# A change to a kernel

A Trainium2 kernel in raw Bass. Each change is traced through the code before it is run; then its result is given, and at the end why.

## The inputs

From the reference program:

~~~python
D_MODEL = 1024
BATCH = 1
SEQ = 512
DEPTH = 1
CHUNK = 64
Q_BLOCK = 128
POOL_WIDTH = D_MODEL // 2
POOL_WINDOWS = (2, 4, 8, 16)
N_POOL_GROUPS = len(POOL_WINDOWS)
POOL_GROUP = POOL_WIDTH // N_POOL_GROUPS
SB_HEAD_DIM = 64
SB_HEADS = (D_MODEL // 2) // SB_HEAD_DIM
SB_WIDTH = SB_HEADS * SB_HEAD_DIM
IN_WIDTH = POOL_WIDTH + 3 * SB_WIDTH
N_BRANCHES = 2
D_FF = 4 * D_MODEL
RMS_EPS = 1e-6
DEPTH_2 = 2
N_META = 16
N_A_LAYERS = DEPTH_2 // 2
N_B_LAYERS = DEPTH_2 - N_A_LAYERS
NORM_EPS = 1e-6
GDN_QK_HEADS = 8
GDN_V_HEADS = 16
GDN_DK = 128
GDN_DV = 128
GDN_CONV = 4
GDN_CHUNK = 64
GDN_QK_W = GDN_QK_HEADS * GDN_DK
GDN_V_W = GDN_V_HEADS * GDN_DV
GDN_CONV_W = 2 * GDN_QK_W + GDN_V_W
GDN_IN_W = GDN_CONV_W + GDN_V_W + 2 * GDN_V_HEADS
MLA_HEADS = 16
MLA_NOPE = 128
MLA_ROPE = 64
MLA_V = 128
MLA_Q_RANK = 256
MLA_KV_RANK = 128
MLA_QK = MLA_NOPE + MLA_ROPE
MLA_V_W = MLA_HEADS * MLA_V
MLA_IN_W = MLA_Q_RANK + MLA_V_W
ROPE_THETA = 10000.0
def setup_inputs(seed=0):
    out = dict(first_inputs(seed))
    for name, value in second_inputs(seed + 1).items():
        if name != "x":
            out[name + "_2"] = value
    return out
def setup_inputs(seed=0):
    import zlib
    import numpy as np
    out = dict(_drawn_inputs(seed))
    spreads = {}
    factors = {'pool_scale': 3.732,
     'b_gate': 8.0,
     'g_post_mix': 3.021,
     'g_pre_mlp': 3.278,
     'g_post_mlp': 3.426,
     'pre_norm_2': 2.696,
     'post_norm_2': 3.822,
     'gdn_out_norm_2': 5.064,
     'kv_norm_2': 5.725,
     'kv_latent_norm_2': 5.904,
     'mla_q_latent_norm_2': 8.0}
    for name, (base, spread) in spreads.items():
        noise = np.random.default_rng([zlib.crc32(name.encode()), seed]).standard_normal(out[name].shape)
        drawn = base * np.exp(spread * noise) if base else spread * noise
        out[name] = __import__('jax').numpy.asarray(drawn.astype(out[name].dtype))
    for name, factor in factors.items():
        out[name] = (out[name] * factor).astype(out[name].dtype)
    return out
~~~

## The kernel

This version passes the check below. Parts that the changes do not touch are left out, as marked.

~~~python
import concourse.bass as bass
import numpy as np
from concourse import mybir
from contextlib import ExitStack
F32 = mybir.dt.float32
FR = mybir.dt.float32r
BF16 = mybir.dt.bfloat16
ALU = mybir.AluOpType
ACT = mybir.ActivationFunctionType
AX = mybir.AxisListType
P = 128
D = 1024
KT = D // P
SEQ, META = 512, 16
T = META + SEQ
HALF = T // 2
PW = KT * P
RING = 4
AHEAD = 2
NG = 4
# ... lines 21 to 29 left out
P_BR = P_GATE + 8
P_OUT = P_BR + 8
P_FF = P_OUT + 8
P_GDN = P_FF + 64
# ... lines 34 to 65 left out
LAG = 3
# ... lines 67 to 76 left out
def build(nc, A, out):
    ctx = ExitStack()
    with ctx:
# ... lines 80 to 85 left out
        X = sb("x_res", KT * T)[:].rearrange("p (k t) -> p k t", k=KT)
# ... lines 87 to 113 left out
        HS = sb("h_split", 2 * KT * T, FR)[:].rearrange("p (h k t) -> p h k t", h=2, k=KT)
# ... lines 115 to 120 left out
        tiny = sb("tiny", 16)
        F = sb("work", 9408)
# ... lines 123 to 131 left out
        PS = ctx.enter_context(nc.psum_tensor("ps", [P, 8, 512], F32))
# ... lines 133 to 137 left out
        N1 = norm_scratch(F, 6208, SEQ)
# ... lines 139 to 166 left out
        mixf = F[:, 0:4096].rearrange("p (k t) -> p k t", k=KT)
# ... lines 168 to 231 left out
        def sem(name):
            if name not in sems:
                sems[name] = ctx.enter_context(nc.semaphore(name))
            return sems[name]
        landed = [sem(f"landed{i}") for i in range(RING)]
        hi_ready = sem("hi_ready")
        lo_ready = sem("lo_ready")
        used = sem("panel_used")
        def mat(i, n=P):
            return mats[0:n, i, 0:n]
        def col(name, i=0, n=P):
            return cols[0:n, COL[name] + i:COL[name] + i + 1]
        def turn(p, i, length):
            return p if i is None else p + i * length
        def split_high(act, p, i=None, length=0):
            s = p % RING
            rounds = 16 * (p // RING + 1)
            act.wait_ge(landed[s], rounds if i is None else rounds + i * (16 * length // RING))
            if p >= RING:
                act.wait_ge(used, turn(p - RING + 1, i, length))
            act.activation(wsp[:, s, 0, :], raw[:, s, :], ACT.Copy).then_inc(hi_ready, 1)
        def split_low(pool, p, i=None, length=0):
            s = p % RING
            pool.wait_ge(hi_ready, turn(p + 1, i, length))
            pool.tensor_tensor(wsp[:, s, 1, :], raw[:, s, :], wsp[:, s, 0, :].bitcast(F32),
                               ALU.subtract).then_inc(lo_ready, 1)
        def mm3(pe, o, wh, wl, xh, xl, start, stop):
            pe.matmul(o, wh, xh, start=start, stop=False)
            pe.matmul(o, wh, xl, start=False, stop=False)
            return pe.matmul(o, wl, xh, start=False, stop=stop)
# ... lines 262 to 266 left out
        def panel(p, kt):
            s = p % RING
            c = slice(kt * P, (kt + 1) * P)
            return wsp[:, s, 0, c], wsp[:, s, 1, c]
        def tile_512(pe, p, b, x, i=None, length=0, x_ready=None, signal=True):
            pe.wait_ge(lo_ready, turn(p + 1, i, length))
            for kt in range(KT):
                if x_ready is not None:
                    pe.wait_ge(*split_ready(x_ready, kt + 1))
                last = mm3(pe, PS[:, b, :], *panel(p, kt), x[:, 0, kt, META:T], x[:, 1, kt, META:T],
                           kt == 0, kt == KT - 1)
            last.then_inc(used, 1)
        def tile_T(pe, p, b, x, i=None, length=0, x_ready=None):
            pe.wait_ge(lo_ready, turn(p + 1, i, length))
            for kt in range(KT):
                if x_ready is not None:
                    pe.wait_ge(*split_ready(x_ready, kt + 1))
                last = mm3t(pe, b, *panel(p, kt), x, kt, kt == 0, kt == KT - 1)
            last.then_inc(used, 1)
        NORMS = ["n1", "nA", "n2", "nB", "n3", "nC", "n4", "nD"]
# ... lines 287 to 308 stand in the diff
            if kt >= 2:
                act.wait_ge(*squares_read(tag, kt - 2))
            act.activation(N["sq"][kt % 2], src(kt), ACT.Square).then_inc(sem("norm_sq"), 1)
        def norm_squares(act, tag, src, N, ready=None):
# ... lines 313 to 319 stand in the diff
                              ALU.add).then_inc(sem("norm_sum"), 1)
        def norm_sum(dve, tag, N):
            for kt in range(1, KT - 1):
                norm_sum_step(dve, tag, N, kt)
# ... lines 324 to 330 stand in the diff
                                         start=kt == 0, stop=kt == KT - 1)
                    last.then_inc(sem("norm_acc"), 1)
                return
            pe.wait_ge(*squares_read(tag, KT - 2))
            parts = ((b, slice(0, HALF)), (b + 1, slice(HALF, T))) if wide else ((b, slice(0, SEQ)),)
# ... lines 336 to 342 stand in the diff
            last.then_inc(sem("norm_mean"), 1)
        def norm_rsqrt(act, tag, N, wide, b=4, to=None):
# ... lines 345 to 358 stand in the diff
                        dve.wait_ge(*split_ready(tag, kt - 1))
                    dve.scalar_tensor_tensor(out=N["tmp"][kt % 2], in0=src(kt), scalar=col(gain, kt),
# ... lines 361 to 376 stand in the diff
                dve.scalar_tensor_tensor(out=N["tmp"][kt % 2], in0=src(kt), scalar=col(gain, kt),
# ... lines 378 to 384 stand in the diff
        def gained_high(act, tag, kt, dst, src, gain, ready=None):
            if ready is not None:
# ... lines 387 to 398 stand in the diff
        def hs(c):
            return lambda part, kt: HS[:, part, kt, c]
# ... lines 401 to 423 left out
        def sigmoid(act, count, buf, out_ap):
            act.wait_ge(sem("sig_min"), count)
            act.activation(buf, buf, ACT.Ln, bias=1.0).then_inc(sem("sig_ln"), 1)
            act.wait_ge(sem("sig_ln"), count)
            act.activation(out_ap, buf, ACT.Exp, scale=-1.0).then_inc(sem("sigmoid"), 1)
# ... lines 429 to 431 left out
        def joined(ap, l, odd):
            if len(ap.shape) == 2:
                return ap.rearrange("p (q two b) -> p q two b", two=2, b=2 ** l)[:, :, odd, :]
# ... lines 435 to 440 stand in the diff
            for q in range(4):
                sp.dma_start(X[:, 2 * q:2 * q + 2, META:T], A["x"][:, 2 * q:2 * q + 2, :]).then_inc(sem(f"x_in{q}"), 16)
            sp.dma_start(cols[:, :], A["cols"]).then_inc(sem("consts_in"), 16)
            sp.dma_start(mats[:, 0:NEG_TRIL_16, :], A["mats"][:, 0:NEG_TRIL_16, :]).then_inc(sem("consts_in"), 16)
            for p in range(RING):
# ... lines 446 to 448 left out
            sp.dma_start(X[:, :, 0:META], A["meta"]).then_inc(sem("late_in"), 16)
# ... lines 450 to 453 left out
            def refill(p, i=None, length=0):
                sp.wait_ge(lo_ready, turn(p + 1, i, length))
                src = A["w"][p + RING] if i is None else \
                    A["w"][bass.ds(i * length + (p + RING), 1)].rearrange("a p n -> p (a n)")
                sp.dma_start(raw[:, p % RING, :], src).then_inc(landed[p % RING], 16)
# ... lines 459 to 516 left out
            for k in range(KT):
                sp.wait_ge(*added("nD", k))
                sp.dma_start(out[:, k, :], X[:, k, META:T]).then_inc(sem("stored"), 16)
            sp.wait_ge(sem("stored"), 16 * KT)
        @block.gpsimd
        def _(pool):
            for p in range(P_PAIR + AHEAD):
                split_low(pool, p)
# ... lines 525 to 533 stand in the diff
            pool.memset(F[:, 0:KT * T], 0.0).then_inc(sem("acc_zero"), 1)
            def gdn_group(g, first):
                def low(j):
                    p, i, length = gdn_panel(j, g)
                    split_low(pool, p + AHEAD, i, length)
                w, wt = lane(lane_w), lane(lane_wt)
                def eliminate(k):
                    n = BLK - 1 - k
                    tmp = lane_tmp[:, 0:n * k].rearrange("p (i j) -> p i j", j=k)
# ... lines 543 to 548 left out
                    pool.tensor_tensor(below, below, tmp, ALU.subtract).then_inc(sem("g_lane"), 1)
# ... lines 550 to 616 left out
        def _(act):
            act.preload_act_table_set("natural_log_exp_and_others")
            norm_squares(act, "n1", lambda k: X[:, k, REAL], N1, ready=lambda k: (sem(f"x_in{k // 2}"), 16))
# ... lines 620 to 712 left out
            for j in range(8):
# ... lines 714 to 716 left out
                act.wait_ge(used, P_GATE + j + 1)
                act.activation(ge[b], PS[:, b, :], ACT.Exp, scale=-1.0, bias=negb[:, 8 + j:9 + j])\
                   .then_inc(sem("sig_exp"), 1)
                sigmoid(act, 8 + j + 1, ge[b], gates[:, 4 + j, :])
            with act.Fori(0, 2) as i:
                for j in range(4):
                    split_high(act, P_BR + AHEAD + j, i, 4)
# ... lines 724 to 741 stand in the diff
            def ff_round(r, last=False, first=False):
# ... lines 743 to 749 stand in the diff
                    act.wait_ge(sem("ff_relu"), c)
                    act.activation(relu2[b], relu[b], ACT.Square).then_inc(sem("ff_sq"), 1)
                    act.wait_ge(sem("ff_sq"), c)
                    act.activation(Y[:, 0, m, REAL], relu2[b], ACT.Copy).then_inc(sem("ff_hi"), 1)
                for m in range(8):
                    split_high(act, P_FF + AHEAD + 8 + m, r, 16)
# ... lines 756 to 797 left out
            def gdn_group(g, first):
# ... lines 799 to 820 left out
                    act.activation(two(l2r[t % 2]), acc2(6), ACT.Ln, bias=col("eps")).then_inc(sem("l2_ln"), 1)
                    act.wait_ge(sem("l2_ln"), c)
                    act.activation(l2r[t % 2], l2r[t % 2], ACT.Exp, scale=-0.5).then_inc(sem("l2_rs"), 1)
                def decays(c):
# ... lines 825 to 829 left out
                    for h in range(HG):
                        act.activation(e[:, h, :], PS[0:n, DECAY_BANK[c], h * P:h * P + n], ACT.Abs,
                                       scale=1.0 if c else -1.0,
                                       bias=smg[0:n, 2, c, h:h + 1]).then_inc(sem("g_eabs"), 1)
# ... lines 834 to 930 left out
                    act.activation(RO[:, :, 0:n], bank(2, n), ACT.Ln, bias=col("eps")).then_inc(sem("g_oln"), 1)
# ... lines 932 to 977 left out
                norm_square(act, "nC", lambda m: accT[:, m, :], NK, k, lambda m: (sem("g_add"), 8 * NG + m + 1))
# ... lines 979 to 1001 left out
            act.activation(NK["sq"][0], rt[1], ACT.Square).then_inc(sem("lat_act"), 1)
            split_high(act, P_KV + 5)
            act.wait_ge(sem("lat_pe"), 1)
            act.activation(two(rt[0]), acc2(0), ACT.Ln, bias=col("eps")).then_inc(sem("lat_act"), 1)
# ... lines 1006 to 1011 left out
            act.activation(gate_rs, NK["rs"][:, META:T], ACT.Copy).then_inc(sem("lat_act"), 1)
# ... lines 1013 to 1016 left out
            act.activation(qrs, PS[:, 3, :], ACT.Ln, bias=col("eps")).then_inc(sem("lat_act"), 1)
# ... lines 1018 to 1089 left out
            norm_squares(act, "nD", lambda k: accT[:, k, REAL], N2r, ready=lambda k: (sem("m_add"), 8 * NG + k + 1))
            norm_rsqrt(act, "nD", N2r, False, to=PS[:, 7, :])
        @block.vector
        def _(dve):
# ... lines 1094 to 1104 left out
            dve.memset(tiny[:, 9:10], 0.0).then_inc(sem("mix_ev"), 2)
# ... lines 1106 to 1159 left out
            with dve.Fori(0, 4) as i:
# ... lines 1161 to 1179 left out
                for j, b in enumerate((2, 3)):
                    r = slice(64 * j, 64 * j + 64)
                    dve.wait_ge(sem("o_hi"), gst(i, 2, j + 1))
                    dve.tensor_tensor(Y[r, 1, bass.ds(4 + i, 1), REAL].rearrange("p a t -> p (a t)"), PS[r, b, :],
                                      Y[r, 0, bass.ds(4 + i, 1), REAL].rearrange("p a t -> p (a t)").bitcast(F32),
                                      ALU.subtract).then_inc(sem("o_lo"), 1)
# ... lines 1186 to 1189 left out
            for m in range(8):
                b = m % 2
                dve.wait_ge(used, P_BR + m + 1)
# ... lines 1193 to 1196 left out
                dve.wait_ge(sem("br_free"), 2 + m + 1)
                dve.tensor_tensor(br_a[b], br_a[b], br_b[b], ALU.add).then_inc(sem("br_sum"), 1)
# ... lines 1199 to 1229 stand in the diff
                    b, c = m % 2, gst(r, 8, m + 1)
                    dve.wait_ge(used, turn(P_FF + m + 1, r, 16))
                    if m >= 2:
                        dve.wait_ge(sem("ff_sq"), gst(r, 8, m - 1))
                    dve.scalar_tensor_tensor(out=relu[b], in0=PS[:, m % 4, :], scalar=0.0, in1=N1["rs"],
# ... lines 1235 to 1238 left out
                for m in range(8):
                    dve.wait_ge(used, turn(P_FF + 8 + m + 1, r, 16))
                    dve.wait_ge(sem("ff_add"), gst(r, 8, m + 1))
                    dve.tensor_tensor(acc1[:, m, :], acc1[:, m, :], PS[:, m % 4, :], ALU.add)\
                       .then_inc(sem("ff_add"), 1)
# ... lines 1244 to 1283 left out
            def gdn_group(g, first):
# ... lines 1285 to 1480 left out
                def low_y(t):
                    dve.wait_ge(sem("z_hi"), gst(g, 4, t + 1))
                    dve.tensor_tensor(YX[:, 1, t, :], zrow[t], YX[:, 0, t, :].bitcast(F32), ALU.subtract)\
                       .then_inc(sem("z_lo"), 1)
                def add_out(m):
                    if first:
                        return
# ... lines 1488 to 1494 stand in the diff
                copy_z(2)
                for c in range(CHUNKS):
# ... lines 1497 to 1557 left out
                low_y(3)
            gdn_groups(gdn_group)
            for m in range(8):
# ... lines 1561 to 1567 stand in the diff
                if m >= 2:
                    norm_sum_step(dve, "nC", NK, m - 1)
            def low_kv(k):
# ... lines 1571 to 1577 stand in the diff
                dve.scalar_tensor_tensor(out=NK["tmp"][k % 2], in0=accT[:, k, :], scalar=col("post_norm_0", k),
                                         in1=NK["rs"], op0=ALU.mult, op1=ALU.mult)\
# ... lines 1580 to 1586 stand in the diff
                        low_kv(k - 2)
                    low_kv(k - 1)
            low_kv(KT - 1)
            dve.memset(tiny[:, 8:9], 0.0).then_inc(sem("m_add"), 8)
# ... lines 1591 to 1597 stand in the diff
            dve.wait_ge(sem("rows_moved"), 16 + 64 * NG + 16)
            dve.tensor_tensor(two(rk[0]), acc2(2), two(rope[:, 0, :]), ALU.mult).then_inc(sem("lat_dve"), 1)
            dve.tensor_tensor(two(rk[1]), acc2(4), two(rope[:, 1, :]), ALU.mult).then_inc(sem("lat_dve"), 1)
            dve.wait_ge(sem("lat_dve"), 3)
            dve.tensor_tensor(rk[0], rk[0], rk[1], ALU.add).then_inc(sem("lat_dve"), 1)
            dve.wait_ge(sem("lat_dve"), 4)
            dve.tensor_tensor(krope, rk[0], NK["rs"], ALU.mult).then_inc(sem("lat_dve"), 1)
            def scaled_latent(t):
                dve.wait_ge(used, P_KV + 3 + t + 1)
                dve.tensor_tensor(qlat[t], PS[:, 6 + t, :], NK["rs"][:, META:T], ALU.mult).then_inc(sem("lat_dve"), 1)
# ... lines 1608 to 1627 left out
            def mla_group(g, first):
# ... lines 1629 to 1658 left out
                def gate_y(t):
                    dve.wait_ge(sem("z_silu"), gst(g, 4, 16 + t + 1))
                    dve.wait_ge(sem("m_oev"), gst(g, 16, UNITS.index((t, 3 if t % 2 == 0 else 1)) + 1))
                    dve.tensor_tensor(mz[t], QN[:, t, :], mz[t], ALU.mult).then_inc(sem("z_y"), 1)
                def add_out(m):
# ... lines 1664 to 1670 stand in the diff
                for u in range(17):
                    if u < 16:
                        b, i, at = u % 2, UNITS[u][1], gst(g, 16, u + 1)
                        dve.wait_ge(sem("m_s"), at)
                        s_ap = PS[:, 4 + 2 * b, 0:META + P * (i + 1)] if i < 3 else acc2(4 + 2 * b)
                        dve.tensor_reduce(tiny[:, 4 + b:5 + b], s_ap, AX.X if i < 3 else AX.XY, ALU.max)\
# ... lines 1677 to 1712 left out
                low_y(t, 28 + t + 1)
            for m in range(8):
# ... lines 1715 to 1721 stand in the diff
                if m >= 2:
                    norm_sum_step(dve, "nD", N2r, m - 1)
            norm_add(dve, "nD", lambda k: accT[:, k, REAL], "post_norm_1", N2r, REAL, PS[:, 7, :])
        @block.tensor
        def _(pe):
# ... lines 1727 to 1824 left out
            for j in range(8):
                pe.wait_ge(lo_ready, P_BR + j + 1)
# ... lines 1827 to 1829 left out
                for kt in range(KT):
                    last = mm3(pe, PS[:, 2 * ((j + 1) % 2) + kt // 4, :], *panel(P_BR + j, kt),
# ... lines 1832 to 1838 stand in the diff
                    if j == 0:
                        pe.wait_ge(sem("br_lo"), kt + 1)
# ... lines 1841 to 1871 stand in the diff
                        pe.wait_ge(sem("ff_add"), gst(r, 8, m + 5))
                    tile_512(pe, P_FF + m, m % 4, HS, r, 16)
                pe.wait_ge(sem("ff_relu"), gst(r, 8, 8))
                for m in range(8):
                    if m >= 4:
                        pe.wait_ge(sem("ff_add"), gst(r, 8, 8 + m - 3))
                    pe.wait_ge(lo_ready, turn(P_FF + 8 + m + 1, r, 16))
# ... lines 1879 to 1883 left out
                    last.then_inc(used, 1)
# ... lines 1885 to 1907 left out
            def gdn_group(g, first):
                def ready(j):
# ... lines 1910 to 2190 left out
                        last.then_inc(used if m % 2 else sem("out_half"), 1)
                for c in range(CHUNKS):
# ... lines 2193 to 2230 left out
                    if c:
                        pe.wait_ge(sem("g_qd"), later)
                        pe.wait_ge(sem("g_store"), at - 1)
                        for h in range(HG):
                            pe.matmul(quads(4, h, P, n), S[:, h, :], QD[:, h, 0:n], start=h == 0, stop=False,
                                      skip_group_check=True)
# ... lines 2237 to 2254 left out
            pe.wait_ge(sem("g_vb"), CHUNKS * NG)
            pe.wait_ge(sem("g_oln"), CHUNKS * NG)
            for t in range(4):
                pe.wait_ge(lo_ready, P_KV - 4 + t + 1)
                for half in range(2):
                    m = 2 * t + half
                    if m >= 2:
                        pe.wait_ge(sem("g_add"), 8 * NG + m - 1)
                    for kt in range(4):
                        if m == 0:
                            pe.wait_ge(sem("z_lo"), 4 * NG - 4 + kt + 1)
                        last = mm3t(pe, 2 * half, *panel(P_KV - 4 + t, 4 * half + kt), YX, kt, kt == 0, kt == 3)
# ... lines 2267 to 2285 stand in the diff
                last = pe.matmul(PS[:, a, 0:HALF], mat(MEAN_128), NK["sq"][0][:, a * HALF:(a + 1) * HALF],
                                 start=True, stop=True)
            last.then_inc(sem("lat_pe"), 1)
            tile_512(pe, P_KV + 4, 7, HS)
# ... lines 2290 to 2295 left out
            def mla_group(g, first):
                def panel_split(j):
                    p, i, length = mla_panel(j, g)
                    pe.wait_ge(lo_ready, turn(p + 1, i, length))
# ... lines 2300 to 2323 left out
                    last.then_inc(used if m % 2 else sem("out_half"), 1)
# ... lines 2325 to 2441 left out
                    last.then_inc(used if half else sem("out_half"), 1)
            norm_mean(pe, "nD", N2r, False)
def host_layout(inp):
# ... lines 2445 to 2452 left out
    def packed(w):
        t = tiles(w)
        per = KT // t.shape[2]
# ... lines 2456 to 2481 left out
    up = f["kv_w_up_2"].reshape(128, 16, 2, 128)
# ... lines 2483 to 2546 left out
~~~

## The check

Each version is built for the chip and then run in the instruction-level simulator with its race detector on. The run must end, and the outputs must be finite and agree with the reference within bounds. A version can fail by a data race, a semaphore race, a deadlock, NaN or inf, wrong values, a read of memory that it has not written, or a refusal by the build. The simulator fills memory that was never written with NaN and refuses most reads of bytes that still belong to an earlier tile.

## Change 1, to the kernel above

~~~diff
--- before.py
+++ after.py
@@ -287,22 +287,30 @@
         SPLITS = ["n1", "n2", "n3", "n4", "n5"]
         SCALED = ["n1", "n3"]
         ADDS = ["nA", "nB", "nC", "nD"]
-        ON_PE = ["n2", "n3", "n4"]
-        ON_DVE = ["n1", "nA", "nB", "nC", "nD"]
-        def nth(tag, k, per=KT, among=NORMS):
-            return per * among.index(tag) + k
-        def split_ready(tag, k):
-            return sem("norm_lo"), nth(tag, k, among=SPLITS)
+        ON_PE = ["n3", "n4"]
+        ON_DVE = ["n1", "nA", "n2", "nB", "nC", "nD"]
         POOL_ADDS = (3, 5, 7)
         DVE_ADDS = (0, 1, 2, 4, 6)
+        COUNTED = {"norm_sq": (NORMS, KT), "norm_ln": (NORMS, 1), "norm_rs": (NORMS, 1), "norm_acc": (ON_PE, KT),
+                   "norm_sum": (ON_DVE, KT - 2), "norm_mean": (ON_DVE, 1), "norm_branch": (ADDS, KT),
+                   "norm_added": (ADDS, len(DVE_ADDS)), "norm_added_pool": (ADDS, len(POOL_ADDS)),
+                   "norm_hi": (SPLITS, KT), "norm_lo": (SPLITS, KT), "norm_scaled": (SCALED, KT)}
+        MORE = {("norm_sq", "nA"): 4, ("norm_sum", "nA"): 3, ("norm_mean", "nA"): 1, ("norm_ln", "nA"): 1,
+                ("norm_rs", "nA"): 1, ("norm_branch", "nA"): KT, ("norm_added", "nA"): len(DVE_ADDS),
+                ("norm_added_pool", "nA"): len(POOL_ADDS), ("norm_hi", "n2"): KT, ("norm_lo", "n2"): KT}
+        def nth(name, tag, k):
+            tags, per = COUNTED[name]
+            return sum(per + MORE.get((name, t), 0) for t in tags[:tags.index(tag)]) + k
+        def split_ready(tag, k):
+            return sem("norm_lo"), nth("norm_lo", tag, k)
         def added(tag, k):
             if k in POOL_ADDS:
-                return sem("norm_added_pool"), nth(tag, POOL_ADDS.index(k) + 1, len(POOL_ADDS), among=ADDS)
-            return sem("norm_added"), nth(tag, DVE_ADDS.index(k) + 1, len(DVE_ADDS), among=ADDS)
+                return sem("norm_added_pool"), nth("norm_added_pool", tag, POOL_ADDS.index(k) + 1)
+            return sem("norm_added"), nth("norm_added", tag, DVE_ADDS.index(k) + 1)
         def squares_read(tag, k):
             if tag in ON_PE:
-                return sem("norm_acc"), nth(tag, k + 1, among=ON_PE)
-            return sem("norm_sum"), nth(tag, max(1, k), KT - 2, among=ON_DVE)
+                return sem("norm_acc"), nth("norm_acc", tag, k + 1)
+            return sem("norm_sum"), nth("norm_sum", tag, max(1, k))
         def norm_square(act, tag, src, N, kt, ready=None):
             if ready is not None:
                 act.wait_ge(*ready(kt))
@@ -313,7 +321,7 @@
             for kt in range(KT):
                 norm_square(act, tag, src, N, kt, ready)
         def norm_sum_step(dve, tag, N, kt):
-            dve.wait_ge(sem("norm_sq"), nth(tag, kt + 1))
+            dve.wait_ge(sem("norm_sq"), nth("norm_sq", tag, kt + 1))
             if kt > 1:
                 dve.wait_ge(*squares_read(tag, kt - 1))
             dve.tensor_tensor(N["sum"], N["sq"][0] if kt == 1 else N["sum"], N["sq"][kt % 2],
@@ -324,7 +332,7 @@
         def norm_mean(pe, tag, N, wide, b=4, m=MEAN_D):
             if tag in ON_PE:
                 for kt in range(KT):
-                    pe.wait_ge(sem("norm_sq"), nth(tag, kt + 1))
+                    pe.wait_ge(sem("norm_sq"), nth("norm_sq", tag, kt + 1))
                     for a in range(2 if wide else 1):
                         w = HALF if wide else SEQ
                         last = pe.matmul(PS[:, b + a, 0:w], mat(m), N["sq"][kt % 2][:, a * w:(a + 1) * w],
@@ -336,7 +344,7 @@
             for bank_, r in parts:
                 pe.matmul(PS[:, bank_, 0:r.stop - r.start], mat(m), N["sum"][:, r], start=True, stop=False,
                           skip_group_check=True)
-            pe.wait_ge(sem("norm_sq"), nth(tag, KT))
+            pe.wait_ge(sem("norm_sq"), nth("norm_sq", tag, KT))
             for bank_, r in parts:
                 last = pe.matmul(PS[:, bank_, 0:r.stop - r.start], mat(m), N["sq"][(KT - 1) % 2][:, r],
                                  start=False, stop=True, skip_group_check=True)
@@ -345,14 +353,14 @@
             if tag in ON_PE:
                 act.wait_ge(*squares_read(tag, KT - 1))
             else:
-                act.wait_ge(sem("norm_mean"), nth(tag, 1, 1, among=ON_DVE))
+                act.wait_ge(sem("norm_mean"), nth("norm_mean", tag, 1))
             src = acc2(b) if wide else PS[:, b, :]
             dst = two(N["rs"]) if wide else N["rs"]
             act.activation(dst, src, ACT.Ln, bias=col("eps")).then_inc(sem("norm_ln"), 1)
-            act.wait_ge(sem("norm_ln"), nth(tag, 1, 1))
+            act.wait_ge(sem("norm_ln"), nth("norm_ln", tag, 1))
             act.activation(N["rs"] if to is None else to, N["rs"], ACT.Exp, scale=-0.5).then_inc(sem("norm_rs"), 1)
         def norm_apply(dve, tag, src, gain, N, lo_at, need=None):
-            dve.wait_ge(sem("norm_rs"), nth(need or tag, 1, 1))
+            dve.wait_ge(sem("norm_rs"), nth("norm_rs", need or tag, 1))
             for kt in range(KT + 1):
                 if kt < KT:
                     if kt >= 2:
@@ -361,16 +369,16 @@
                                              in1=N["rs"], op0=ALU.mult, op1=ALU.mult)\
                        .then_inc(sem("norm_scaled"), 1)
                 if kt:
-                    dve.wait_ge(sem("norm_hi"), nth(tag, kt, among=SPLITS))
+                    dve.wait_ge(sem("norm_hi"), nth("norm_hi", tag, kt))
                     dve.tensor_tensor(lo_at(1, kt - 1), N["tmp"][(kt - 1) % 2],
                                       lo_at(0, kt - 1).bitcast(F32), ALU.subtract)\
                        .then_inc(sem("norm_lo"), 1)
         def norm_high(act, tag, N, at):
             for kt in range(KT):
-                act.wait_ge(sem("norm_scaled"), nth(tag, kt + 1, among=SCALED))
+                act.wait_ge(sem("norm_scaled"), nth("norm_scaled", tag, kt + 1))
                 act.activation(at(0, kt), N["tmp"][kt % 2], ACT.Copy).then_inc(sem("norm_hi"), 1)
         def norm_add(dve, tag, src, gain, N, c, rs):
-            dve.wait_ge(sem("norm_rs"), nth(tag, 1, 1))
+            dve.wait_ge(sem("norm_rs"), nth("norm_rs", tag, 1))
             for kt in range(KT):
                 if kt >= 2:
                     dve.wait_ge(*added(tag, kt - 2))
@@ -378,7 +386,7 @@
                                          in1=rs, op0=ALU.mult, op1=ALU.mult)\
                    .then_inc(sem("norm_branch"), 1)
                 if kt in DVE_ADDS:
-                    dve.wait_ge(sem("norm_branch"), nth(tag, kt + 1, among=ADDS))
+                    dve.wait_ge(sem("norm_branch"), nth("norm_branch", tag, kt + 1))
                     dve.tensor_tensor(X[:, kt, c], X[:, kt, c], N["tmp"][kt % 2], ALU.add)\
                        .then_inc(sem("norm_added"), 1)
             dve.wait_ge(*added(tag, KT - 1))
@@ -387,12 +395,12 @@
                 act.wait_ge(*ready)
             act.activation(dst, src, ACT.Copy, scale=col(gain, kt)).then_inc(sem("norm_hi"), 1)
         def gained_low(dve, tag, kt, dst, src, gain, hi):
-            dve.wait_ge(sem("norm_hi"), nth(tag, kt + 1, among=SPLITS))
+            dve.wait_ge(sem("norm_hi"), nth("norm_hi", tag, kt + 1))
             dve.scalar_tensor_tensor(out=dst, in0=src, scalar=col(gain, kt), in1=hi.bitcast(F32),
                                      op0=ALU.mult, op1=ALU.subtract).then_inc(sem("norm_lo"), 1)
         def norm_add_odd(pool, tag, N, c):
             for kt in POOL_ADDS:
-                pool.wait_ge(sem("norm_branch"), nth(tag, kt + 1, among=ADDS))
+                pool.wait_ge(sem("norm_branch"), nth("norm_branch", tag, kt + 1))
                 pool.tensor_tensor(X[:, kt, c], X[:, kt, c], N["tmp"][1], ALU.add)\
                     .then_inc(sem("norm_added_pool"), 1)
         REAL, ALL = slice(META, T), slice(0, T)
@@ -435,6 +443,33 @@
             return ap.rearrange("p h (q two b) -> p h q two b", two=2, b=2 ** l)[:, :, :, odd, :]
         def gst(i, n, k):
             return i * n + k
+        MIX_HALVES = (slice(0, SEQ // 2), slice(SEQ // 2, SEQ))
+        MIX_WHOLE = 4
+        MIX_BANKS = (4, 5, 6, 7, 0, 1, 2, 3)
+        def mix_tokens(h):
+            return slice(META + MIX_HALVES[h].start, META + MIX_HALVES[h].stop)
+        def mix_bank(h, j):
+            return PS[:, MIX_BANKS[4 * h + j - MIX_WHOLE], 0:SEQ // 2]
+        def mix_taken(h, j):
+            return sem("mix_ev"), 2 + (j + 1 if j < MIX_WHOLE else j + 4 * h + 1)
+        def mix_sq(h, j):
+            return sem("norm_sq"), nth("norm_sq", "nA", j + 1 if j < MIX_WHOLE else j + 4 * h + 1)
+        def mix_sum(h, j):
+            return sem("norm_sum"), nth("norm_sum", "nA", j if j < MIX_WHOLE else j + 3 * h)
+        def mix_mean(h):
+            return sem("norm_mean"), nth("norm_mean", "nA", h + 1)
+        def mix_root(name, h):
+            return sem(name), nth(name, "nA", h + 1)
+        def mix_branch(h, k):
+            return sem("norm_branch"), nth("norm_branch", "nA", KT * h + k + 1)
+        def mix_added(h, k):
+            if k in POOL_ADDS:
+                return sem("norm_added_pool"), nth("norm_added_pool", "nA", len(POOL_ADDS) * h + POOL_ADDS.index(k) + 1)
+            return sem("norm_added"), nth("norm_added", "nA", len(DVE_ADDS) * h + DVE_ADDS.index(k) + 1)
+        def mix_high(h, k):
+            return sem("norm_hi"), nth("norm_hi", "n2", KT * h + k + 1)
+        def mix_low(h, k):
+            return sem("norm_lo"), nth("norm_lo", "n2", KT * h + k + 1)
         block = ctx.enter_context(nc.Block())
         @block.sync
         def _(sp):
@@ -525,9 +560,21 @@
             with pool.Fori(0, (P_FF - P_PAIR) // RING) as i:
                 for j in range(RING):
                     split_low(pool, P_PAIR + AHEAD + j, i, RING)
-            norm_add_odd(pool, "nA", N1, REAL)
+            def add_mix(h):
+                c = mix_tokens(h)
+                for k in POOL_ADDS:
+                    pool.wait_ge(*mix_branch(h, k))
+                    pool.tensor_tensor(X[:, k, c], X[:, k, c], N1["tmp"][1][:, MIX_HALVES[h]], ALU.add)\
+                        .then_inc(sem("norm_added_pool"), 1)
+            add_mix(0)
+            for j in range(2):
+                split_low(pool, P_FF + AHEAD + j)
+            add_mix(1)
+            pool.wait_ge(*mix_branch(1, KT - 1))
             pool.memset(F[:, 0:KT * SEQ], 0.0).then_inc(sem("acc_zero"), 1)
-            with pool.Fori(0, (P_GDN - P_FF) // RING) as i:
+            for j in range(2, RING):
+                split_low(pool, P_FF + AHEAD + j)
+            with pool.Fori(1, (P_GDN - P_FF) // RING) as i:
                 for j in range(RING):
                     split_low(pool, P_FF + AHEAD + j, i, RING)
             norm_add_odd(pool, "nB", N1, REAL)
@@ -724,18 +771,51 @@
                     act.wait_ge(sem("br_sum"), gst(i, 4, j + 1))
                     act.activation(HS[:, 0, bass.ds(4 * i + j, 1), REAL].rearrange("p a t -> p (a t)"),
                                    br_a[j % 2], ACT.Copy).then_inc(sem("br_hi"), 1)
-            def square_mix(m):
-                norm_square(act, "nA", lambda k: mixf[:, k, :], N1, m, lambda k: (sem("mix_ev"), 2 + k + 1))
-            for m in range(8):
-                split_high(act, P_OUT + AHEAD + m)
-                if m:
-                    square_mix(m - 1)
-            square_mix(7)
-            norm_rsqrt(act, "nA", N1, False)
+            def square_mix(h, j):
+                r = slice(0, SEQ) if j < MIX_WHOLE else MIX_HALVES[h]
+                act.wait_ge(*mix_taken(h, j))
+                if j >= 2:
+                    act.wait_ge(*mix_sum(h, max(1, j - 2)))
+                act.activation(N1["sq"][j % 2][:, r], mixf[:, j, r], ACT.Square).then_inc(sem("norm_sq"), 1)
+            def root_mix(h):
+                r = MIX_HALVES[h]
+                act.wait_ge(*mix_mean(h))
+                act.activation(N1["rs"][:, r], PS[:, 4 + h, 0:SEQ // 2], ACT.Ln, bias=col("eps"))\
+                   .then_inc(sem("norm_ln"), 1)
+                act.wait_ge(*mix_root("norm_ln", h))
+                act.activation(N1["rs"][:, r], N1["rs"][:, r], ACT.Exp, scale=-0.5).then_inc(sem("norm_rs"), 1)
+            def high_ff(h, k):
+                c = mix_tokens(h)
+                act.wait_ge(*mix_added(h, k))
+                act.activation(HS[:, 0, k, c], X[:, k, c], ACT.Copy, scale=col("g_pre_mlp", k))\
+                   .then_inc(sem("norm_hi"), 1)
+            split_high(act, P_OUT + AHEAD)
+            for j in range(MIX_WHOLE):
+                split_high(act, P_OUT + AHEAD + 1 + j)
+                square_mix(0, j)
+            split_high(act, P_OUT + AHEAD + MIX_WHOLE + 1)
+            for j in range(MIX_WHOLE, KT):
+                square_mix(0, j)
+            split_high(act, P_FF)
+            root_mix(0)
+            square_mix(1, 4)
+            high_ff(0, 0)
+            high_ff(0, 1)
+            split_high(act, P_FF + 1)
+            square_mix(1, 5)
+            for k in (2, 3, 4):
+                high_ff(0, k)
+            square_mix(1, 6)
+            split_high(act, P_FF + 2)
+            high_ff(0, 5)
+            square_mix(1, 7)
+            high_ff(0, 6)
+            high_ff(0, 7)
+            split_high(act, P_FF + 3)
+            root_mix(1)
             for k in range(KT):
-                gained_high(act, "n2", k, HS[:, 0, k, REAL], X[:, k, REAL], "g_pre_mlp", ready=added("nA", k))
-                norm_square(act, "n2", lambda m: X[:, m, REAL], N1, k)
-            split_high(act, P_FF + AHEAD)
+                high_ff(1, k)
+            norm_squares(act, "n2", lambda k: X[:, k, REAL], N1)
             norm_rsqrt(act, "n2", N1, False)
             def square_ff(m):
                 norm_square(act, "nB", lambda k: acc1[:, k, :], N1, m, lambda k: (sem("ff_add"), 8 + 24 + k + 1))
@@ -743,7 +823,7 @@
                 for m in range(8):
                     b = m % 2
                     c = gst(r, 8, m + 1)
-                    if m or not first:
+                    if m >= 2 or not first:
                         split_high(act, P_FF + AHEAD + m, r, 16)
                     if m >= 2:
                         act.wait_ge(sem("ff_lo"), gst(r, 8, m - 1))
@@ -1199,31 +1279,77 @@
                 dve.wait_ge(sem("br_hi"), m + 1)
                 dve.tensor_tensor(HS[:, 1, m, REAL], br_a[b], HS[:, 0, m, REAL].bitcast(F32), ALU.subtract)\
                    .then_inc(sem("br_lo"), 1)
-            for m in range(8):
-                dve.wait_ge(used, P_OUT + m + 1)
-                dve.tensor_copy(mixf[:, m, :], PS[:, 2 + m % 2, :]).then_inc(sem("mix_ev"), 1)
-                if m >= 2:
-                    norm_sum_step(dve, "nA", N1, m - 1)
-            def low_ff(k):
-                gained_low(dve, "n2", k, HS[:, 1, k, REAL], X[:, k, REAL], "g_pre_mlp", HS[:, 0, k, REAL])
             dve.memset(tiny[:, 8:9], 0.0).then_inc(sem("ff_add"), 8)
-            dve.wait_ge(sem("norm_rs"), nth("nA", 1, 1))
-            for k in range(KT):
+            def take_mix(h, j):
+                if j < MIX_WHOLE or h:
+                    dve.wait_ge(used, P_OUT + j + 1)
+                else:
+                    dve.wait_ge(sem("out_half"), j - MIX_WHOLE + 1)
+                if j < MIX_WHOLE:
+                    dve.tensor_copy(mixf[:, j, :], PS[:, 2 + j % 2, :]).then_inc(sem("mix_ev"), 1)
+                else:
+                    dve.tensor_copy(mixf[:, j, MIX_HALVES[h]], mix_bank(h, j)).then_inc(sem("mix_ev"), 1)
+            def sum_mix(h, j):
+                r = slice(0, SEQ) if j < MIX_WHOLE else MIX_HALVES[h]
+                total = N1["sum"][:, r]
+                dve.wait_ge(*mix_sq(h, j))
+                if j > 1:
+                    dve.wait_ge(*mix_sum(h, j - 1))
+                dve.tensor_tensor(total, N1["sq"][0][:, r] if j == 1 else total, N1["sq"][j % 2][:, r], ALU.add)\
+                   .then_inc(sem("norm_sum"), 1)
+            def add_mix(h, k):
+                r, c = MIX_HALVES[h], mix_tokens(h)
+                dve.wait_ge(*mix_root("norm_rs", h))
                 if k >= 2:
-                    dve.wait_ge(*added("nA", k - 2))
-                dve.scalar_tensor_tensor(out=N1["tmp"][k % 2], in0=mixf[:, k, :], scalar=col("g_post_mix", k),
-                                         in1=N1["rs"], op0=ALU.mult, op1=ALU.mult)\
+                    dve.wait_ge(*mix_added(h, k - 2))
+                dve.scalar_tensor_tensor(out=N1["tmp"][k % 2][:, r], in0=mixf[:, k, r], scalar=col("g_post_mix", k),
+                                         in1=N1["rs"][:, r], op0=ALU.mult, op1=ALU.mult)\
                    .then_inc(sem("norm_branch"), 1)
                 if k in DVE_ADDS:
-                    dve.wait_ge(sem("norm_branch"), nth("nA", k + 1, among=ADDS))
-                    dve.tensor_tensor(X[:, k, REAL], X[:, k, REAL], N1["tmp"][k % 2], ALU.add)\
+                    dve.wait_ge(*mix_branch(h, k))
+                    dve.tensor_tensor(X[:, k, c], X[:, k, c], N1["tmp"][k % 2][:, r], ALU.add)\
                        .then_inc(sem("norm_added"), 1)
-                if k % 2:
-                    if k > 1:
-                        low_ff(k - 2)
-                    low_ff(k - 1)
-            low_ff(KT - 1)
-            dve.wait_ge(sem("norm_rs"), nth("n2", 1, 1))
+            def low_ff(h, k):
+                c = mix_tokens(h)
+                dve.wait_ge(*mix_high(h, k))
+                dve.scalar_tensor_tensor(out=HS[:, 1, k, c], in0=X[:, k, c], scalar=col("g_pre_mlp", k),
+                                         in1=HS[:, 0, k, c].bitcast(F32), op0=ALU.mult, op1=ALU.subtract)\
+                   .then_inc(sem("norm_lo"), 1)
+            for j in range(KT):
+                take_mix(0, j)
+                if j >= 2:
+                    sum_mix(0, j - 1)
+            take_mix(1, 4)
+            add_mix(0, 0)
+            add_mix(0, 1)
+            low_ff(0, 0)
+            take_mix(1, 5)
+            sum_mix(1, 4)
+            add_mix(0, 2)
+            low_ff(0, 1)
+            add_mix(0, 3)
+            low_ff(0, 2)
+            take_mix(1, 6)
+            sum_mix(1, 5)
+            add_mix(0, 4)
+            low_ff(0, 3)
+            add_mix(0, 5)
+            low_ff(0, 4)
+            take_mix(1, 7)
+            sum_mix(1, 6)
+            add_mix(0, 6)
+            low_ff(0, 5)
+            add_mix(0, 7)
+            low_ff(0, 6)
+            low_ff(0, 7)
+            for k in range(KT):
+                add_mix(1, k)
+                if k >= 2:
+                    low_ff(1, k - 2)
+            low_ff(1, 6)
+            low_ff(1, 7)
+            norm_sum(dve, "n2", N1)
+            dve.wait_ge(sem("norm_rs"), nth("norm_rs", "n2", 1))
             dve.wait_ge(sem("acc_zero"), 1)
             def ff_round(r, last=False):
                 for m in range(8):
@@ -1488,7 +1614,7 @@
                     if m % 2:
                         tile_used(12 + m // 2)
                     else:
-                        dve.wait_ge(sem("out_half"), gst(g, 4, m // 2 + 1 - 4))
+                        dve.wait_ge(sem("out_half"), 4 + gst(g, 4, m // 2 + 1 - 4))
                     dve.wait_ge(sem("g_add"), gst(g, 8, m + 1 - 8))
                     dve.tensor_tensor(two(accT[:, m, :]), two(accT[:, m, :]), acc2(6), ALU.add)\
                        .then_inc(sem("g_add"), 1)
@@ -1561,7 +1687,7 @@
                 if m % 2:
                     dve.wait_ge(used, P_KV - 4 + m // 2 + 1)
                 else:
-                    dve.wait_ge(sem("out_half"), 4 * (NG - 1) + m // 2 + 1)
+                    dve.wait_ge(sem("out_half"), 4 + 4 * (NG - 1) + m // 2 + 1)
                 dve.wait_ge(sem("g_add"), 8 * (NG - 1) + m + 1)
                 dve.tensor_tensor(two(accT[:, m, :]), two(accT[:, m, :]), acc2(2 * (m % 2)), ALU.add)\
                    .then_inc(sem("g_add"), 1)
@@ -1571,7 +1697,7 @@
                 gained_low(dve, "n4", k, Y[:, 1, k, :], X[:, k, :], "kv_norm", Y[:, 0, k, :])
             def low_in(k):
                 gained_low(dve, "n5", k, HS[:, 1, k, REAL], X[:, k, REAL], "pre_norm_1", HS[:, 0, k, REAL])
-            dve.wait_ge(sem("norm_rs"), nth("nC", 1, 1))
+            dve.wait_ge(sem("norm_rs"), nth("norm_rs", "nC", 1))
             for k in range(KT):
                 if k >= 2:
                     dve.wait_ge(*added("nC", k - 2))
@@ -1580,7 +1706,7 @@
                    .then_inc(sem("norm_branch"), 1)
                 if k in DVE_ADDS:
                     dve.wait_ge(sem("x_in1" if k > 1 else "x_in0"), 32)
-                    dve.wait_ge(sem("norm_branch"), nth("nC", k + 1, among=ADDS))
+                    dve.wait_ge(sem("norm_branch"), nth("norm_branch", "nC", k + 1))
                     dve.tensor_tensor(X[:, k, :], X[:, k, :], NK["tmp"][k % 2], ALU.add).then_inc(sem("norm_added"), 1)
                 if k % 2:
                     if k > 1:
@@ -1591,7 +1717,7 @@
             for k in range(6):
                 low_in(k)
             dve.wait_ge(used, P_KV + 3)
-            dve.wait_ge(sem("norm_rs"), nth("n4", 1, 1))
+            dve.wait_ge(sem("norm_rs"), nth("norm_rs", "n4", 1))
             dve.tensor_tensor(two(rt[1]), acc2(0), two(NK["rs"]), ALU.mult).then_inc(sem("lat_dve"), 1)
             low_in(6)
             low_in(7)
@@ -1664,7 +1790,7 @@
                     if m % 2:
                         panel_used(7 + m // 2)
                     else:
-                        dve.wait_ge(sem("out_half"), gst(g, 4, 4 * NG + m // 2 + 1 - 4))
+                        dve.wait_ge(sem("out_half"), gst(g, 4, 4 + 4 * NG + m // 2 + 1 - 4))
                     dve.wait_ge(sem("m_add"), gst(g, 8, m + 1 - 8))
                     dve.tensor_tensor(accT[:, m, REAL], accT[:, m, REAL], PS[:, FILL[m % 2], :], ALU.add)\
                        .then_inc(sem("m_add"), 1)
@@ -1715,7 +1841,7 @@
                 if m % 2:
                     dve.wait_ge(used, PANELS - 4 + m // 2 + 1)
                 else:
-                    dve.wait_ge(sem("out_half"), 4 * NG + 4 * (NG - 1) + m // 2 + 1)
+                    dve.wait_ge(sem("out_half"), 4 + 4 * NG + 4 * (NG - 1) + m // 2 + 1)
                 dve.wait_ge(sem("m_add"), 24 + m + 1)
                 dve.tensor_tensor(accT[:, m, REAL], accT[:, m, REAL], PS[:, TAIL[m % 4], :], ALU.add)\
                    .then_inc(sem("m_add"), 1)
@@ -1832,7 +1958,7 @@
                                Y[:, 0, kt, REAL], Y[:, 1, kt, REAL], kt % 4 == 0, kt % 4 == 3)
                 last.then_inc(used, 1)
             pe.wait_ge(sem("br_free"), 2 + 7)
-            for j in range(8):
+            for j in range(MIX_WHOLE):
                 pe.wait_ge(sem("mix_ev"), j + 1)
                 pe.wait_ge(lo_ready, P_OUT + j + 1)
                 for kt in range(KT):
@@ -1841,31 +1967,76 @@
                     last = mm3(pe, PS[:, 2 + j % 2, :], *panel(P_OUT + j, kt), HS[:, 0, kt, REAL], HS[:, 1, kt, REAL],
                                kt == 0, kt == KT - 1)
                 last.then_inc(used, 1)
-            norm_mean(pe, "nA", N1, False)
+            def out_tile_half(h, j):
+                c = mix_tokens(h)
+                if h == 0:
+                    pe.wait_ge(lo_ready, P_OUT + j + 1)
+                elif MIX_BANKS[4 * h + j - MIX_WHOLE] >= 2:
+                    pe.wait_ge(*mix_taken(0, MIX_BANKS[4 * h + j - MIX_WHOLE]))
+                for kt in range(KT):
+                    last = mm3(pe, mix_bank(h, j), *panel(P_OUT + j, kt), HS[:, 0, kt, c], HS[:, 1, kt, c],
+                               kt == 0, kt == KT - 1)
+                last.then_inc(used if h else sem("out_half"), 1)
+            def mean_mix(h):
+                r, b = MIX_HALVES[h], 4 + h
+                pe.wait_ge(*mix_taken(0, MIX_WHOLE + h))
+                pe.wait_ge(*mix_sum(h, KT - 2))
+                pe.matmul(PS[:, b, 0:SEQ // 2], mat(MEAN_D), N1["sum"][:, r], start=True, stop=False,
+                          skip_group_check=True)
+                pe.wait_ge(*mix_sq(h, KT - 1))
+                pe.matmul(PS[:, b, 0:SEQ // 2], mat(MEAN_D), N1["sq"][(KT - 1) % 2][:, r], start=False, stop=True,
+                          skip_group_check=True).then_inc(sem("norm_mean"), 1)
+            for j in range(MIX_WHOLE, KT):
+                out_tile_half(0, j)
+            for j in range(MIX_WHOLE, KT):
+                out_tile_half(1, j)
+                if j == MIX_WHOLE:
+                    mean_mix(0)
+            def first_ups():
+                def up_half(h, m, kt):
+                    c = mix_tokens(h)
+                    last = mm3(pe, PS[:, m, MIX_HALVES[h]], *panel(P_FF + m, kt), HS[:, 0, kt, c], HS[:, 1, kt, c],
+                               kt == 0, kt == KT - 1)
+                    if h and kt == KT - 1:
+                        last.then_inc(used, 1)
+                def up_ready(m):
+                    pe.wait_ge(lo_ready, P_FF + m + 1)
+                    pe.wait_ge(*mix_taken(1, MIX_WHOLE + m))
+                up_ready(0)
+                for kt in range(KT):
+                    pe.wait_ge(*mix_low(0, kt))
+                    up_half(0, 0, kt)
+                    if kt == LAG:
+                        mean_mix(1)
+                        up_ready(1)
+                    if kt >= LAG:
+                        up_half(0, 1, kt - LAG)
+                for kt in range(KT - LAG, KT):
+                    up_half(0, 1, kt)
+                for m in range(2, 4):
+                    up_ready(m)
+                    for kt in range(KT):
+                        up_half(0, m, kt)
+                for m in range(4):
+                    for kt in range(KT):
+                        if m == 0:
+                            pe.wait_ge(*mix_low(1, kt))
+                        up_half(1, m, kt)
+                    if m == 2:
+                        norm_mean(pe, "n2", N1, False)
             def ff_round(r, last=False, first=False):
-                pe.wait_ge(lo_ready, turn(P_FF + 2, r, 16))
                 pe.wait_ge(sem("ff_add"), gst(r, 8, 6))
-                def up(m, kt):
-                    last = mm3(pe, PS[:, m, :], *panel(P_FF + m, kt), HS[:, 0, kt, REAL], HS[:, 1, kt, REAL],
-                               kt == 0, kt == KT - 1)
-                    if kt == KT - 1:
-                        last.then_inc(used, 1)
-                for kt in range(KT):
-                    if first:
-                        pe.wait_ge(*split_ready("n2", kt + 1))
-                    up(0, kt)
-                    if first:
-                        pe.wait_ge(sem("norm_sq"), nth("n2", kt + 1))
-                        pe.matmul(PS[:, 4, :], mat(MEAN_D), N1["sq"][kt % 2], start=kt == 0, stop=kt == KT - 1)\
-                          .then_inc(sem("norm_acc"), 1)
-                        if kt >= LAG:
-                            up(1, kt - LAG)
-                    else:
-                        up(1, kt)
                 if first:
-                    for kt in range(KT - LAG, KT):
-                        up(1, kt)
-                for m in range(2, 8):
+                    first_ups()
+                else:
+                    pe.wait_ge(lo_ready, turn(P_FF + 2, r, 16))
+                    for kt in range(KT):
+                        for m in range(2):
+                            last_ = mm3(pe, PS[:, m, :], *panel(P_FF + m, kt), HS[:, 0, kt, REAL],
+                                        HS[:, 1, kt, REAL], kt == 0, kt == KT - 1)
+                            if kt == KT - 1:
+                                last_.then_inc(used, 1)
+                for m in range(4 if first else 2, 8):
                     if m >= 4:
                         pe.wait_ge(sem("ff_relu"), gst(r, 8, m - 3))
                     else:
@@ -2267,19 +2438,19 @@
                     last.then_inc(used if half else sem("out_half"), 1)
             norm_mean(pe, "nC", NK, True)
             pe.wait_ge(lo_ready, P_KV + 3)
-            pe.wait_ge(sem("norm_rs"), nth("nC", 1, 1))
+            pe.wait_ge(sem("norm_rs"), nth("norm_rs", "nC", 1))
             for kt in range(KT):
                 pe.wait_ge(*split_ready("n4", kt + 1))
                 for t in range(3):
                     last = mm3t(pe, 2 * t, *panel(P_KV + t, kt), Y, kt, kt == 0, kt == KT - 1)
                     if kt == KT - 1:
                         last.then_inc(used, 1)
-                pe.wait_ge(sem("norm_sq"), nth("n4", kt + 1))
+                pe.wait_ge(sem("norm_sq"), nth("norm_sq", "n4", kt + 1))
                 for a in range(2):
                     last = pe.matmul(PS[:, 6 + a, 0:HALF], mat(MEAN_D), NK["sq"][kt % 2][:, a * HALF:(a + 1) * HALF],
                                      start=kt == 0, stop=kt == KT - 1)
                 last.then_inc(sem("norm_acc"), 1)
-            pe.wait_ge(sem("norm_ln"), nth("n4", 1, 1))
+            pe.wait_ge(sem("norm_ln"), nth("norm_ln", "n4", 1))
             tile_512(pe, P_KV + 3, 6, HS, x_ready="n5")
             pe.wait_ge(sem("lat_act"), 1)
             for a in range(2):
~~~

### Trace

1. Hunks in order.
- Helper hunk: `nth` now takes the semaphore name, `MORE` adds extra counts, and n2 moves from ON_PE to ON_DVE.
- norm_* helpers: their waits take the new `nth`.
- New mix_* helpers: `MIX_BANKS` 4..7 then 0..3, token halves of 256.
- Pool: two-half adds, moved memset, panels P_FF+2..5 split outside the loop, `Fori(1, ...)`.
- ACT: new order of squares, roots, highs and splits; `m >= 2 or not first`.
- DVE: `take_mix`, `sum_mix`, `add_mix`, `low_ff` in halves; ff_add memset earlier; `norm_sum` for n2.
- GDN and MLA: out_half constants grow by 4.
- PE: half tiles, `mean_mix`, `first_ups`, n2 mean by sum.

2. Counts. nA on norm_sq is 8+4 = 12: four whole tiles, four for half 0, four for half 1 (`j + 4 * h + 1` gives 9..12). norm_sum is 6+3 = 9: j=1..6, then 7, 8, 9. norm_mean, norm_ln and norm_rs each count 2. norm_branch is 16, norm_added 10, norm_added_pool 6. n2 on norm_hi and norm_lo is 16 each, after n1's 8. ACT issues highs h0 k0..7, then h1 k0..7; DVE issues lows in the same order, ending `low_ff(1, 6)`, `low_ff(1, 7)`. n2's sum base is 6+9 = 15 and its mean base 3. norm_acc now starts with n3. Issued increments equal every total.

3. mix_ev starts at 2 by the memset. `mix_taken` gives 3..6 for whole tiles, 7..10 for half 0, 11..14 for half 1, the order in which DVE calls `take_mix`. out_half rises by 4 in the mix. GDN g=1, m=0 waits 4+4+1-4 = 5, the first of group 0. MLA g=1, m=0 waits 4+4+16+1-4 = 21, the first after 4+16. The tails add 4 likewise.

4. PSUM reuse. Does a half tile overwrite an unread bank? Half 1 uses banks 0..3. Banks 2 and 3 wait `mix_taken(0, 2)` and `(0, 3)`, exactly the last whole tiles there. Banks 0 and 1 last held branch tile 7. Tile 0 waited br_lo up to 8, and DVE's eighth br_lo follows br_hi 8, br_sum 8 and `br_free` 10, so they are free. Banks 4 and 5 get means after `mix_taken(0, 4)` and `(0, 5)`. Readers of banks 4..7 in the attention part are left out; the branch matmuls need the complete Y first, but direct proof is not printed.

5. `first_ups` puts both halves of one tile in bank m. Does the second `start` damage the first? In bank 0, h=0 kt 0..7 finishes before h=1 begins; banks 1, 2, 3 likewise. The Trainium skill's PSUM page says first_mm clears bits over the bank, not data. Half 0 is a finished group, so its sums stay. `up_ready(m)` waits `mix_taken(1, 4 + m)`, the copy out of bank m, and DVE reads only after `used`, which rises with h=1's last kt.

6. HS overwrite: out tiles read HS while `high_ff` replaces it. high_ff(0, ·) follows `root_mix(0)`, hence mean 0, which PE issues after out_tile_half(1,4). MATMULs complete in program order, so all half-0 reads are over. Tiles (1,5..7) read only half-1 columns. high_ff(1, ·) follows mean 1, issued after all out tiles. No column is overwritten while needed.

7. sq, sum, tmp, rs.
- square_mix(1,4) overwrites sq[0]'s second half, last read by sum 2; it waits mix_sum(1,2) = 2. (1,5) waits 3, (1,6) waits 7, (1,7) waits 8.
- sum_mix(1,4) waits mix_sum(1,3) = 3, the last whole-width sum.
- mean_mix(0) reads the first halves of sum and sq[1], and the half-1 squares and sums change the other halves: disjoint.
- add_mix for k≥2 waits the add of k-2. add_mix(1,0) and (1,1) write the other tmp half from the one Pool may still read.
- root_mix(1) writes rs 256..511; DVE's half-0 branches read 0..255.
- n2's first squares on sq[0] and sq[1] come after high_ff(1,7), hence after mean 1. n2's sum comes after norm_rs of half 1.
- tmp and sum are now live together, which the old order did not need. `norm_scratch` is left out. Six 512-wide rows packed from 6208 would end at 9280, below 9408, so separate rows fit; the aliasing cannot be seen.

8. mixf and the Pool memset: `pool.wait_ge(*mix_branch(1, KT - 1))` is the sixteenth branch, the last DVE read of mixf. All ACT squares precede mean 1, on which that branch depends. The memset cannot overtake a reader.

9. Panels. ACT splits P_OUT+2..7, then P_FF..P_FF+3, then P_FF+4 at m=2: none missed or doubled. Pool's old loop ends at P_FF+1; then P_FF+2, +3, +4, +5, and `Fori(1, ...)` starts at P_FF+6. The split of P_FF waits used P_OUT+5, raised only by out_tile_half(1,4), the last reader of that slot, so the half-0 tiles rightly do not raise `used`.

10. Deadlock.
- ACT at split P_FF waits PE (1,4), issued before mean 0. Mean 0 needs sq(0,7), already issued, and sum(0,6).
- ACT high_ff(0,0) and (0,1) need only DVE adds, so split P_FF+1 proceeds on used P_OUT+6. Pool then leaves its loop and adds k=3.
- DVE low_ff(0,2) waits ACT's high (0,2), which waits DVE's add 2, already issued. take_mix(1,6) waits PE (1,6), which needs only bank 2. sum_mix(1,5) waits square (1,5), before ACT's k=2..4.
- DVE add_mix(0,5) waits Pool's add 3; low_ff(0,3) waits high 3.
- PE at kt=3 does mean_mix(1): sum 9 and sq 12 need take_mix(1,7), behind low_ff(0,4), which needs only high 4. PE needed mix_low(0,3) first, and DVE reaches it with no PE help beyond the out tiles.
- Pool splits P_FF+2 and P_FF+3 after adds 3, 5, 7. split_high of P_FF+3 waits used P_FF, raised by out (1,7); no cycle.

11. Tail of the round. PE's n2 mean sits after m=2 of half 1. ACT's n2 squares wait DVE sums, issued after low_ff(1,7), and none of them waits on PE. Bank 4 was read by root_mix(0) long before. DVE then waits norm_rs n2 and acc_zero; the memset stands before Pool's P_FF+4 split, which needs ACT's m=2. ff_add is 8 from the memset, so PE's 6 is met, and the skipped m=2, 3 waits (7 and 8) were already met by 8.

12. Operands: DVE and ACT read PSUM as F32, Pool touches only SBUF, and each half tile is 256 columns inside one bank. All are legal.

13. Weighing: every count, ring slot and hazard printed closes. The riskiest new access is the half-1 HS overwrite by `high_ff`, closed by `act.wait_ge(*mix_mean(h))` behind PE's in-order out tiles. What remains is unseen: scratch aliasing and the earlier use of banks 4..7. The forecast is a pass.

Verdict before the run: it passes the check (chance of passing: 85 in 100).

### Result

The version passed the check. It also gave the right result on a Trainium2 chip.

## Why change 1 passed

A near version deadlocked:

~~~text
DeadlockException: Deadlock detected!
simulate(): machine quiescent with 27 timeline(s) still parked — deadlock:
  core 0 I-17960: parked on SemWait { wait: SyncWait { sync_type: semaphore, id: 105, ant_name: Some("lo_ready"), wait_mode: sem_ge_reg, wait_value: None, wait_reg: Some("SP_tmp_75") }, receive_overhead_ns: 0 }
  core 0 I-1916: parked on SemWait { wait: SyncWait { sync_type: semaphore, id: 138, ant_name: Some("norm_mean"), wait_mode: sem_ge_imm, wait_value: Some(3), wait_reg: None }, receive_overhead_ns: 8 }
[cut]
~~~

From that version to this one:

~~~diff
--- before.py
+++ after.py
@@ -1280,4 +1280,5 @@
                 dve.tensor_tensor(HS[:, 1, m, REAL], br_a[b], HS[:, 0, m, REAL].bitcast(F32), ALU.subtract)\
                    .then_inc(sem("br_lo"), 1)
+            dve.memset(tiny[:, 8:9], 0.0).then_inc(sem("ff_add"), 8)
             def take_mix(h, j):
                 if j < MIX_WHOLE or h:
@@ -1349,5 +1350,4 @@
             low_ff(1, 7)
             norm_sum(dve, "n2", N1)
-            dve.memset(tiny[:, 8:9], 0.0).then_inc(sem("ff_add"), 8)
             dve.wait_ge(sem("norm_rs"), nth("norm_rs", "n2", 1))
             dve.wait_ge(sem("acc_zero"), 1)
~~~

The easiest place to break is the cycle through PE's entry to the first feed-forward round. PE runs `pe.wait_ge(sem("ff_add"), gst(r, 8, 6))` before `first_ups()`, and only inside `first_ups()`, at `kt == LAG`, does it issue `mean_mix(1)`. ACT's `root_mix(1)` waits for that mean, and DVE's `add_mix(1, 0)` waits for the resulting `norm_rs`. DVE must therefore raise `ff_add` before the second half's adds. The line `dve.memset(tiny[:, 8:9], 0.0).then_inc(sem("ff_add"), 8)`, placed ahead of `take_mix`, does so: 8 covers PE's 6, and of PE's work the memset stands behind only waits that come before the mix, such as those for the branch tiles.

The near version puts that memset after `norm_sum(dve, "n2", N1)`, behind every `add_mix(1, k)`. PE waits for `ff_add`, ACT for the mean, DVE for the root. The message fits: `norm_mean` is parked at 3, which is `mix_mean(1)`, since n1 gives 1 and nA gives 2. I-1916 is likely the Ln wait of `root_mix(1)`. I-17960, on `lo_ready` with `SP_tmp_75`, is likely a downstream refill. The PE and DVE waits are not in the printed part.

The deciding rule is from the code: an increment issued on an engine behind a wait that needs that increment never happens. Moving this one memset is the whole difference between the two versions.

The trace in hindsight. The forecast was right. Steps 10 and 11 decided it, but the key edge was only half closed. Step 11 says "ff_add is 8 from the memset, so PE's 6 is met" without placing the memset before `add_mix(1, k)`, and step 10's cycle search leaves that PE wait out.

Step 10 is false in "with no PE help beyond the out tiles": `low_ff(0, 3)` also needs `mean_mix(0)`, through `root_mix(0)`. PE issues it right after `out_tile_half(1, 4)`, so the conclusion stands.

The earlier readers of banks 4 to 7 (step 4) and the layout of `norm_scratch` (step 7) rested on left-out lines. The pass shows no fault there in the simulator, and the chip run gave the right result.

To carry over. When a mean or other PE product is moved inside a later PE phase, list the waits at that phase's entry and check that each increment is issued on its engine before the first wait that needs the moved product.
